# A change to a kernel

A Trainium2 kernel in raw Bass. Each change is traced through the code before it is run; then its result is given, and at the end why.

## The inputs

From the reference program:

~~~python
D_MODEL = 1024
BATCH = 1
SEQ = 256
DEPTH = 1
MEM_LEN = 256
DIFF_HEADS = 4
DIFF_HEAD_DIM = 64
DIFF_WIDTH = DIFF_HEADS * 2 * DIFF_HEAD_DIM
MOBA_HEADS = 8
MOBA_HEAD_DIM = 64
MOBA_WIDTH = MOBA_HEADS * MOBA_HEAD_DIM
MIX_WIDTH = DIFF_WIDTH + MOBA_WIDTH
MOBA_BLOCK = 256
MOBA_TOPK = 3
Q_BLOCK = 128
ROPE_THETA = 500000.0
ROT_DIM = 64 // 4
MEM_HEADS = 4
MEM_HEAD_DIM = D_MODEL // MEM_HEADS
N_EXPERTS = 32
TOP_K = 4
D_FF = D_MODEL
SWIGLU_ALPHA = 1.702
SWIGLU_LIMIT = 7.0
LN_EPS = 1e-5
RMS_EPS = 1e-5
DEEPNORM_ALPHA = (2.0 * DEPTH) ** 0.25
DEEPNORM_BETA = (8.0 * DEPTH) ** -0.25
kernel_name = "hybrid_diffattn_moba_memxattn_moe_deepnorm"
~~~

The reference program's inputs, by name, type and shape:

~~~text
x: float32 [1, 256, 1024]
mem: float32 [1, 256, 1024]
w_in: float32 [1, 1024, 3072]
diff_lambda_q1: float32 [1, 64]
diff_lambda_k1: float32 [1, 64]
diff_lambda_q2: float32 [1, 64]
diff_lambda_k2: float32 [1, 64]
diff_subln_g: float32 [1, 128]
w_mix_out: float32 [1, 1024, 1024]
ln1_g: float32 [1, 1024]
ln1_b: float32 [1, 1024]
mem_ln_g: float32 [1024]
mem_ln_b: float32 [1024]
w_mem_q: float32 [1, 1024, 1024]
w_mem_kv: float32 [1, 1024, 2048]
w_mem_o: float32 [1, 1024, 1024]
ln2_g: float32 [1, 1024]
ln2_b: float32 [1, 1024]
w_router: float32 [1, 1024, 32]
b_router: float32 [1, 32]
w_mlp1: float32 [1, 32, 1024, 2048]
b_mlp1: float32 [1, 32, 2048]
w_mlp2: float32 [1, 32, 1024, 1024]
b_mlp2: float32 [1, 32, 1024]
ln3_g: float32 [1, 1024]
ln3_b: float32 [1, 1024]
~~~

## The kernel

This version passes the check below. Parts that the changes do not touch are left out, as marked.

~~~python
from contextlib import ExitStack
import math
import numpy as np
import concourse.bass as bass
from concourse import mybir
F32 = mybir.dt.float32
F32R = mybir.dt.float32r
BF16 = mybir.dt.bfloat16
I32 = mybir.dt.int32
ALU = mybir.AluOpType
ACT = mybir.ActivationFunctionType
AX = mybir.AxisListType
ds = bass.ds
P = 128
D = 1024
S = 256
NT = S // P
KC = D // P
HD = 64
MAPS = 16
GROUP = 4
SEG = 3 * P
SCALE = HD ** -0.5
MEM_HEADS = 4
MEM_SCALE = (D // MEM_HEADS) ** -0.5
ROT = 8
E = 32
TOPK = 4
SLOTS = 64
# ... lines 30 to 33 left out
ALPHA = 2.0 ** 0.25
LAMBDA_INIT = 0.2
# ... lines 36 to 42 stand in the diff
BY_TILE = [(t, q) for t in range(NT) for q in range(2)]
BY_HALF = [(t, q) for q in range(2) for t in range(NT)]
C_ID, C_IOTA, C_HOT, C_MASK, C_COS, C_SIN, C_TRI = 0, 128, 192, 225, 609, 625, 641
C_KEPT, C_TRIG_END, C_END = 225, 641, 769
BLOCKS = [("in", b) for b in range(6)] + [("kv", 2), ("kv", 3), ("out", 0), ("out", 1), ("kv", 0), ("kv", 1),
# ... lines 48 to 65 left out
    plan, used, by_age = {}, [0] * 8, list(range(8))
# ... lines 67 to 79 left out
    take([("S", m) for m in range(6)] + tiles("mq"))
    take([("S", 6), ("S", 7)], without(tiles("mq")))
# ... lines 82 to 84 left out
    take([("S", m) for m in range(8, 14)] + tiles("vm", 1))
# ... lines 86 to 108 left out
def decoder_layer(nc, a):
    plan, bank_jobs = plan_banks()
    w_dram = {"in": a["w_in"][0], "kv": a["w_mem_kv"][0], "out": a["w_mix_out"][0],
              "q": a["w_mem_q"][0], "o": a["w_mem_o"][0]}
    with ExitStack() as ctx:
        def sb(name, shape, dt=F32):
            return ctx.enter_context(nc.sbuf_tensor(name, shape, dt))
        def sem(name):
            return ctx.enter_context(nc.semaphore(name))
        banks = [ctx.enter_context(nc.psum_tensor(f"bank{i}", [P, 512], F32)) for i in range(8)]
        live = sb("live", [P, 6144])
# ... lines 120 to 125 left out
        rT = live[:, 0:2048].rearrange("p (c n) -> p c n", c=KC)
# ... lines 127 to 130 left out
        lg = live[:, 2560:2560 + NT * E].rearrange("p (t e) -> p t e", t=NT)
        best = live[:, 2624:2624 + NT * 8].rearrange("p (t e) -> p t e", t=NT)
        route = live[:, 2640:2640 + 4 * NT * E].rearrange("p (a t e) -> p a t e", a=4, t=NT)
        mask_b = live[:, 2896:2896 + NT * E // 2].bitcast(BF16).rearrange("p (t e) -> p t e", t=NT)
        h2 = live[:, 4096:6144].rearrange("p (t n) -> p t n", t=NT)
        h_parts = live[:, 0:3072].bitcast(BF16).rearrange("p (t j n) -> p t j n", t=NT, j=3)
        x_e = live[:, 3072:3584].rearrange("p (c n) -> p c n", c=KC)
# ... lines 138 to 144 stand in the diff
        bias_parts, b2 = bias_home[0:96, :], bias_home[96:P, :].bitcast(F32)
        pick = sb("pick", [P, NT, SLOTS], BF16)
        ident_b = sb("ident_b", [P, P], BF16)
        hot = sb("hot", [96, SLOTS], BF16)
        turned_weights = sb("turned_weights", [P, S])
        const = sb("const", [P, C_KEPT])
        pos = sb("pos", [P, NT, E + 1])
        wt = sb("wt", [P, NT, E])
        stats = sb("stats", [P, 2, 2, 6])
        mv_ln = sb("mv_ln", [P, 8, 2])
        ln_s = sb("ln_s", [P, 8, 2])
        small = sb("small", [P, 16])
        half = small[:, 14:15]
# ... lines 158 to 162 left out
        mem_s = turned_weights[:, 128:160].rearrange("p (a h t) -> p a h t", a=4, h=MEM_HEADS)
        ident = const[:, C_ID:C_ID + P]
# ... lines 165 to 170 stand in the diff
        qT = at_place("qT", [P, 4, S], F32, 4)
        kT = at_place("kT", [P, 4, S], F32, 4, 4096)
# ... lines 173 to 183 left out
        gb = at_place("gb", [P, 2, D], F32, 21)
        h = at_place("h", [P, NT, D], F32, 22)
        last_gb = at_place("last_gb", [P, 2, D], F32, 2)
        last_hidT = at_place("last_hidT", [P, 512], F32, 4)
# ... lines 188 to 214 left out
        drained = [sem(f"bank_drained{i}") for i in range(8)]
        x_in, h_in = [sem(f"x_in{i}") for i in range(UNITS)], sem("h_in")
# ... lines 217 to 219 left out
        gb_in, last_gb_in = sem("gb_in"), sem("last_gb_in")
        small_in, bias_in, router_in, b2_in = sem("small_in"), sem("bias_in"), sem("router_in"), sem("b2_in")
        unit_in = [sem(f"unit_in{i}") for i in range(RAW)]
        high_ready, low_ready = sem("high_ready"), sem("low_ready")
        unit_used = sem("unit_used")
# ... lines 225 to 232 stand in the diff
        var_ready, rstd_ready, ln_ready = sem("var_ready"), sem("rstd_ready"), sem("ln_ready")
# ... lines 234 to 239 left out
        part_ready = [sem(f"part_ready{t}") for t in range(NT)]
        rest_ready = [sem(f"rest_ready{t}") for t in range(NT)]
        sweeps_ready = sem("sweeps_ready")
        first_half_in, piece_in = [sem(f"first_half_in{i}") for i in range(HALVES)], [sem(f"piece_in{i}") for i in range(HALVES)]
        up_used, down_used = sem("up_used"), sem("down_used")
        before_last_half_in, last_half_in = ([sem(f"{name}{u}") for u in range(2)] for name in ("before_last_half_in", "last_half_in"))
        hot_ready, hot_used = sem("hot_ready"), sem("hot_used")
        pick_ready, pick_w_ready = sem("pick_ready"), sem("pick_w_ready")
        gathered, x_e_ready = sem("gathered"), sem("x_e_ready")
        up_done, up_read = sem("up_done"), sem("up_read")
# ... lines 250 to 257 left out
        def bank_for(pe, *name):
            b, n = plan[name]
            if n:
                pe.wait_ge(drained[b], n)
            return banks[b]
# ... lines 263 to 266 left out
        def wait_filled(eng, *name):
            b, n = plan[name]
            eng.wait_ge(filled[b], n + 1)
            return banks[b]
# ... lines 271 to 276 left out
        def wait_unit_used(eng, u):
            blk, q = u // UNITS, u % UNITS
            if q < UNITS - 1:
                eng.wait_ge(unit_used, (UNITS - 1) * blk + q + 1)
            else:
                wait_filled(eng, *last_job[blk])
        def expert_src(e, k):
            if k < UPS:
                rows = a["w_mlp1"][0, ds(e, 1), 4 * P * k:4 * P * (k + 1), :]
                return rows.rearrange("a (p c) n -> p (a c n)", c=4)
            return a["w_mlp2"][0, ds(e, 1), :, :].rearrange("a (p c) n -> p (a c n)", c=8)
        def slot(at):
            return ring[:, 4 * at:4 * at + 4, :].rearrange("p a n -> p (a n)")
        def take_part(eng, part, t):
            eng.tensor_tensor(h2[:, t, :], h2[:, t, :], h_parts[:, t, part, :], ALU.subtract).then_inc(rest_ready[t], 1)
        block = ctx.enter_context(nc.Block())
        @block.sync
        def _(sp):
            def load_unit(u):
                tensor, cb = BLOCKS[u // UNITS]
                q = u % UNITS
# ... lines 298 to 301 left out
            def load_gains(gain, bias):
                sp.dma_start(gb[:, 0, :], row(gain)).then_inc(gb_in, 16)
                sp.dma_start(gb[:, 1, :], row(bias)).then_inc(gb_in, 16)
            for q in range(UNITS):
# ... lines 306 to 308 left out
                else:
                    for c, landed in enumerate((first_in, unit_in[0])):
                        sp.dma_start(w_raw[:, 0, c, :], w_dram["in"][P * c:P * (c + 1), 0:512]).then_inc(landed, 16)
# ... lines 312 to 318 left out
            def load_small():
# ... lines 320 to 323 left out
                sp.dma_start(router_in_rows[:, :, :], a["w_router"]).then_inc(router_in, 16)
# ... lines 325 to 331 stand in the diff
                    wait_filled(sp, "S", 15)
                    wait_drained(sp, "S", 15)
                    sp.wait_ge(folded_ready, 1)
                    sp.wait_ge(roped, 4)
                    sp.wait_ge(o_ready, 1)
                    sp.wait_ge(squared, 8)
                elif place == 6:
# ... lines 339 to 361 stand in the diff
                part = slice(8192 * half // 2, 8192 * (half + 1) // 2)
                sp.dma_start(slot(at)[:, part], expert_src(e, k)[:, part]).then_inc((piece_in if half else first_half_in)[at], 16)
            def load_up(e, before, parity):
                for k in range(UPS):
                    if k:
                        sp.wait_ge(up_done, before + 1)
                    else:
                        sp.wait_ge(up_used, before * 3 + 2)
                    load(e, k, 3 * parity + k)
            def load_up_halves(e, before, parity):
                for n in range(2 * UPS):
                    if n < 3:
                        sp.wait_ge(up_used, before * 3 + n + 1)
                    else:
                        sp.wait_ge(up_done, before + 1)
                    load_half(e, n // 2, 3 * parity + n // 2, n % 2)
            def load_down(e, before, parity):
                sp.wait_ge(down_done, before + 1)
                load(e, UPS, 3 * parity + UPS)
            def load_down_halves(e, before, parity):
                sp.wait_ge(down_used, before + 1)
# ... lines 383 to 392 stand in the diff
                if u == RAW + 1:
# ... lines 394 to 399 left out
                if u == 33:
                    sp.wait_ge(ln_ready, 4)
# ... lines 402 to 405 left out
                        sp.dma_start(bias_f[E * i:E * (i + 1), :], a["b_mlp1"][0]).then_inc(bias_in, 16)
# ... lines 407 to 417 stand in the diff
                    load_up(sp.snap(2 * i + parity + 4), sp.snap(2 * i + parity + 2), parity)
                    load_down(sp.snap(2 * i + parity + 3), sp.snap(2 * i + parity + 1), 1 - parity)
            sp.wait_ge(sweeps_ready, 1)
            sweeps = sp.value_load(sweeps_i[0:1, 0:1], min_val=1, max_val=S // SLOTS)
            more = sp.value_load(sweeps_i[0:1, 1:2], min_val=0, max_val=S // SLOTS - 1)
# ... lines 423 to 467 left out
            def step(ins):
                steps[0] += 1
                ins.then_inc(pool_step, 1)
                pool.wait_ge(pool_step, steps[0])
# ... lines 472 to 484 left out
        def _(pe):
# ... lines 486 to 706 left out
            project_rows(14, left_o, (("mo", 0, 0), ("mo", 0, 1)), mem_outputs)
# ... lines 708 to 719 stand in the diff
                for c in chunks:
                    if c % 4 == 0:
                        wait_drained(pe, "rT", t, c // 4)
                    mm = pe.matmul(b[:, 0:E], rT[:, c, P * t:P * (t + 1)], router_g[:, c, :],
                                   start=(c == 0), stop=(c == KC - 1))
# ... lines 725 to 755 stand in the diff
            pe.matmul(b[:, 0:E], tri_b[:, :], mask_b[:, 1, :], start=False, stop=True)
# ... lines 757 to 765 stand in the diff
                pe.wait_ge(drained[i], bank_jobs[i])
            def gather():
                for c in range(KC):
                    for n in range(6):
                        t, part = n // 3, n % 3
                        at = 4 * P * (c // 4) + c % 4
                        mm = pe.matmul(xg[:, SLOTS * c:SLOTS * (c + 1)], h_parts[:, t, part, at:at + 4 * P - 3:4],
                                       pick[:, t, :], start=(n == 0), stop=(n == 5))
                mm.then_inc(gathered, 1)
            def scatter(first=False, last=False):
                weights, rows_out = (last_back, last_y) if last else (back, y_e)
# ... lines 777 to 794 left out
            def add_down_bias(t):
                pe.wait_ge(wtT_ready, 1)
                pe.wait_ge(b2_in, 16)
                for g in range(2):
                    mm = pe.matmul(acc[t][g][:, :], wtT[:, P * t:P * (t + 1)], b2[:, 512 * g:512 * (g + 1)],
                                   start=False, stop=False)
                return mm
            def turn_picks(n):
                pe.wait_ge(pick_w_ready, n)
                for t in range(NT):
                    mm = pe.transpose(xg[:, P * t:P * (t + 1)], pick_w[:, t, :], ident)
                mm.then_inc(turned, 1)
            def turn_hidden(n, to):
                pe.wait_ge(hid_ready, n)
                for q in range(4):
                    mm = pe.transpose(to[:, P * q:P * (q + 1)], glu[:, q:512:4], ident)
# ... lines 811 to 817 stand in the diff
                    for g in range(2):
                        mm = pe.matmul(up[j][64 * g:64 * g + SLOTS, :], hot[:, :], columns(bias_parts, j, g),
                                       start=True, stop=False)
                        if first and j == 0 and g == 0:
                            mm.then_inc(turned, 1)
                mm.then_inc(hot_used, 1)
                def scatter_two_ago():
                    pe.wait_ge(y_ready, earlier[0])
                    pe.wait_ge(back_ready, earlier[1])
# ... lines 827 to 842 stand in the diff
                            mm = pe.matmul(up[j][64 * g:64 * g + SLOTS, :], x_e[:, k, :], columns(row, j, g),
# ... lines 844 to 849 stand in the diff
                        turn_weights()
                    if k == 3 and weights:
                        pe.wait_ge(wtT_ready, 1)
                    if k == 3 and earlier is not None:
                        turn_hidden(earlier[1], ty)
                        turn_picks(earlier[1])
                    if tokens and k % 2 and k < KC - 1:
                        add_tokens(k // 2)
                    if bias and k in (3, 5):
                        add_down_bias(k // 4)
            def gather_next(n):
# ... lines 861 to 874 stand in the diff
                        for g in range(2):
                            col = D * (4 * u + c) + 512 * g
                            mm = pe.matmul(to[64 * g:64 * g + SLOTS, :],
                                           stationary[:, P * c + 64 * u:P * c + 64 * u + SLOTS],
                                           slot(at)[:, col:col + 512],
                                           start=(u == 0 and c == 0), stop=(u == 1 and c == 3))
                    mm.then_inc(down_done if u else down_used, 1)
# ... lines 882 to 931 stand in the diff
        @block.scalar
        def _(act):
            def bias_part(i):
# ... lines 935 to 939 left out
                act.activation(bias_parts[rows, :], bias_f[rows, :], ACT.Copy)\
                    .then_inc(bias_cast if i < 2 else bias_split, 1)
            def copy_rows(name, dst, tiles):
                for t, q in tiles:
                    b = wait_filled(act, name, t, q)
                    act.activation(dst[:, 4 * q:4 * q + 4, P * t:P * (t + 1)],
                                   b[:, :].rearrange("p (c n) -> p c n", c=4), ACT.Copy).then_inc(drained_by(name, t, q), 1)
            units = [0]
            def split(count):
                for _ in range(count):
                    u = units[0]
                    units[0] += 1
                    act.wait_ge(unit_in[u % RAW], 16 * (u // RAW + 1))
                    if u >= SPLIT:
                        wait_unit_used(act, u - SPLIT)
                    act.activation(w_high[:, (u + 2) % SPLIT], w_raw[:, u % RAW], ACT.Copy).then_inc(high_ready, 1)
# ... lines 956 to 1091 left out
            copy_mem_probs(2)
            split_pair(1)
# ... lines 1094 to 1128 stand in the diff
            h_part(2, 0)
            h_part(2, 1)
            def sigmoids(n):
                act.wait_ge(glu_ready, n)
                act.activation(sig, glu, ACT.Sigmoid, scale=SW_ALPHA).then_inc(sig_ready, 1)
            def copy_hidden(n, src, dst):
                act.wait_ge(hid_turned, n)
                act.activation(dst, src, ACT.Copy).then_inc(hidT_ready, 1)
            def copy_result(n, src, dst):
                act.wait_ge(down_done, n)
                act.activation(dst, src, ACT.Copy).then_inc(y_ready, 1)
            sigmoids(1)
            act.wait_ge(gathered, 2)
# ... lines 1142 to 1180 left out
        def _(dve):
            steps = [0]
            def step(ins):
                steps[0] += 1
                ins.then_inc(dve_step, 1)
                dve.wait_ge(dve_step, steps[0])
            def copy_rows(name, dst, tiles):
                for t, q in tiles:
                    b = wait_filled(dve, name, t, q)
                    dve.tensor_copy(dst[:, 4 * q:4 * q + 4, P * t:P * (t + 1)],
                                    b[:, :].rearrange("p (c n) -> p c n", c=4)).then_inc(drained_by(name, t, q), 1)
            units, turns = [0], [0]
            def split(count):
                for _ in range(count):
                    u = units[0]
                    units[0] += 1
                    dve.wait_ge(high_ready, u + 1)
                    dve.tensor_tensor(w_low[:, u % RAW], w_raw[:, u % RAW], w_high[:, (u + 2) % SPLIT].bitcast(F32),
                                      ALU.subtract).then_inc(low_ready, 1)
# ... lines 1200 to 1203 left out
            def split_rows(name, dst, tiles):
                for t, q in tiles:
                    b = wait_filled(dve, name, t, q)
                    at = (slice(4 * q, 4 * q + 4), slice(P * t, P * (t + 1)))
# ... lines 1208 to 1211 left out
            def variance(n):
                step(dve.bn_aggr(mv_ln[:, n, :], stats[:, n % 2, :, :].rearrange("p a b -> p (a b)")))
                dve.tensor_scalar(ln_s[:, n, 0:1], mv_ln[:, n, 1:2], EPS / ALPHA ** 2 if n >= 6 else EPS, None, ALU.add).then_inc(var_ready, 1)
            def apply_norm(n, x, src, gb=gb):
                halves = [slice(0, 512), slice(512, D)]
                for q in range(2):
                    step(dve.scalar_tensor_tensor(out=x[:, halves[q]], in0=src[q], scalar=mv_ln[:, n, 0:1],
                                                  in1=gb[:, 0, halves[q]], op0=ALU.subtract, op1=ALU.mult))
                    if q == 0:
# ... lines 1221 to 1236 stand in the diff
                                         op0=ALU.mult, op1=ALU.add).then_inc(drained_by("lg", t), 1)
                wait_drained(dve, "lg", t)
                dve.wait_ge(rstd_ready, 4 + t + 1)
                step(dve.scalar_tensor_tensor(out=lg[:, t, :], in0=lg[:, t, :], scalar=ln_s[:, 4 + t, 1:2],
                                              in1=folded[:, 1, :], op0=ALU.mult, op1=ALU.add))
                step(dve.max(best[:, t, :], lg[:, t, :]))
                step(dve.memset(best[:, t, TOPK:8], 3e38))
                step(dve.match_replace(route[:, 0, t, :], best[:, t, :], lg[:, t, :], -BIG))
                dve.tensor_tensor(mask_b[:, t, :], route[:, 0, t, :], lg[:, t, :], ALU.not_equal).then_inc(mask_ready, 1)
            def place(t):
                b = wait_filled(dve, "rank", t)
                dve.wait_ge(mask_ready, t + 1)
                ins = dve.scalar_tensor_tensor(out=pos[:, t, 0:E], in0=b[:, 0:E], scalar=1.0, in1=mask_b[:, t, :],
                                               op0=ALU.add, op1=ALU.mult)
                if t == 0:
                    ins.then_inc(drained_by("rank", 0), 1)
                    wait_drained(dve, "rank", 0)
# ... lines 1254 to 1260 stand in the diff
                dve.scalar_tensor_tensor(out=x, in0=x, scalar=ALPHA, in1=b[:, :], op0=ALU.mult, op1=ALU.add)\
                    .then_inc(drained_by(name, cb, t), 1)
# ... lines 1263 to 1295 left out
                    dve.tensor_tensor(scores[:, g % 2, i, :], b[:, 0:SEG], mask, ALU.add).then_inc(drained_by("S", m), 1)
# ... lines 1297 to 1310 left out
            def mix_group(g):
# ... lines 1312 to 1319 left out
                for i, t, at in parts:
                    p0 = scores[:, g % 2, i, at]
                    last = dve.scalar_tensor_tensor(out=p0, in0=p0, scalar=recips[:, g, t, i:i + 1],
# ... lines 1323 to 1399 left out
            for t in range(NT):
                for j in range(4):
                    o = mem_o[:, t, P * j:P * (j + 1)]
                    last = dve.scalar_tensor_tensor(out=o, in0=o, scalar=rms[:, 2, 4 * t + j:4 * t + j + 1], in1=sub_g[:, :],
# ... lines 1404 to 1463 left out
            def copy_picks(to):
                dve.tensor_copy(to[:, :, :], banks[3][:, 0:S].rearrange("p (t n) -> p t n", t=NT)).then_inc(back_ready, 1)
            def mark(e):
                dve.tensor_copy(hot[:, :], const[0:96, ds(C_HOT + e, 1)].broadcast_to([96, SLOTS])).then_inc(hot_ready, 1)
            dve.wait_ge(bias_split, 1)
            mark(0)
# ... lines 1470 to 1503 stand in the diff
                step(dve.tensor_scalar(small[:, 8 + i:9 + i], small[:, 8:9], float(SLOTS * i), small[:, 7 + i:8 + i],
                                       ALU.is_gt, ALU.add))
            dve.tensor_copy(sweeps_i[:, 0:1], small[:, 11:12])
            step(dve.tensor_scalar(small[:, 13:14], small[:, 11:12], -1.0, None, ALU.add))
            dve.tensor_copy(sweeps_i[:, 1:2], small[:, 13:14]).then_inc(sweeps_ready, 1)
            dve.wait_ge(route_exp, 1)
            step(dve.tensor_tensor(route[:, 2], route[:, 2], route[:, 1], ALU.mult))
            step(dve.tensor_reduce(small[:, 2:4], route[:, 2], AX.X, ALU.add))
            step(dve.reciprocal(small[:, 4:6], small[:, 2:4]))
            for t in range(NT):
# ... lines 1514 to 1528 stand in the diff
                    nxt = dve.snap(now + 1)
                    dve.wait_ge(gathered, now)
# ... lines 1531 to 1536 left out
                    dve.wait_ge(up_done, now)
# ... lines 1538 to 1576 left out
def kernel(**inputs):
# ... lines 1578 to 1580 left out
    arrays, args = {}, {}
    for name in _INS:
# ... lines 1583 to 1586 left out
        args[name] = nc.dram_tensor(f"in_{name}", x.shape, mybir.dt.from_np(x.dtype), kind="ExternalInput").ap()
    for name in ("ln2_g", "ln2_b"):
        cols = np.ascontiguousarray(np.asarray(inputs[name])[0].reshape(KC, P).T)
        arrays[f"in_{name}_cols"] = cols
        args[name + "_cols"] = nc.dram_tensor(f"in_{name}_cols", cols.shape, F32, kind="ExternalInput").ap()
# ... lines 1592 to 1597 stand in the diff
    args["out"] = nc.dram_tensor("out", (1, S, D), F32, kind="ExternalOutput").ap()
    decoder_layer(nc, args)
    return _run(nc, [arrays], core_ids=[0]).results[0]["out"]
~~~

## The check

Each version is built for the chip and then run in the instruction-level simulator with its race detector on. The run must end, and the outputs must be finite and agree with the reference within bounds. A version can fail by a data race, a semaphore race, a deadlock, NaN or inf, wrong values, a read of memory that it has not written, or a refusal by the build. The simulator fills memory that was never written with NaN and refuses most reads of bytes that still belong to an earlier tile.

## Change 1, to the kernel above

~~~diff
--- before.py
+++ after.py
@@ -36,7 +36,8 @@
 BIG = 1e30
 UPS, HALVES = 2, 6
 NHALF = 2 * HALVES
-EARLY = {12: [0], 33: [2], 38: [4], 42: [6], 57: [8]}
+EARLY = {12: 0, 33: 2, 38: 4, 42: 6, 57: 8}
+EARLY_LOADS = [1, 1, 1, 1, 1, 2, 1, 1, 2, 2, 2, 1]
 UNITS = 4
 RAW = 8
 SPLIT = 6
@@ -138,7 +139,6 @@
         back = live[:, 3584:3840].rearrange("p (t n) -> p t n", t=NT)
         pick_w = live[:, 3840:4096].rearrange("p (t n) -> p t n", t=NT)
         pick_first = live[:, 3840:3968].rearrange("p (t n) -> p t n", t=NT)
-        first_rows = live[:, 1536:2048]
         y_e, glu, hidT, lin = (live[:, 4096 + 512 * i:4608 + 512 * i] for i in range(4))
         sig = y_e
         bias_home = sb("bias_home", [P, 2 * FF], BF16)
@@ -165,6 +165,7 @@
         iota = const[:, C_IOTA:C_IOTA + SLOTS]
         ring = sb("ring", [P, 2 * NHALF, 2048])
         ring_at = nc.sbuf_base - (2 * NHALF) * 8192
+        token_cols = sb("token_cols", [P, 2, KC])
         def at_place(name, shape, dt, place, skip=0):
             return nc.alloc_sbuf_tensor_at(name, shape, dt, offset=ring_at + 8192 * place + skip)
         qk_raw = at_place("qk_raw", [P, NT, 2, 512], F32, 3)
@@ -225,8 +226,9 @@
         left_high = sem("left_high")
         bias_split = sem("bias_split")
         sums_ready, folded_ready = sem("sums_ready"), sem("folded_ready")
-        first_ready, x_half_ready = sem("first_ready"), sem("x_half_ready")
-        first_summed, first_low_half, first_high_half = sem("first_summed"), sem("first_low_half"), sem("first_high_half")
+        first_ready, x_even, x_odd = sem("first_ready"), sem("x_even"), sem("x_odd")
+        minus_ready, centred, token_cols_in = sem("minus_ready"), sem("centred"), sem("token_cols_in")
+        early_in, first_used, third_in = [sem(f"early_in{i}") for i in range(NHALF)], sem("first_used"), sem("third_in")
         wt_ready, wt_turned, wtT_ready = sem("wt_ready"), sem("wt_turned"), sem("wtT_ready")
         bias_cast, bias_rest = sem("bias_cast"), sem("bias_rest")
         pool_step, dve_step = sem("pool_step"), sem("dve_step")
@@ -325,7 +327,7 @@
                 for i, name in enumerate(("ln2_g", "ln2_b")):
                     sp.dma_start(cols2[:, i, :], a[name + "_cols"]).then_inc(router_in, 16)
                 sp.dma_start(b_router[:, :], row(a["b_router"])).then_inc(router_in, 16)
-            def free_place(place):
+            def free_places(place):
                 if place == 2:
                     wait_filled(sp, "Tmk", 1)
                 elif place == 4:
@@ -339,23 +341,21 @@
                     wait_filled(sp, "PVT", 3)
                 elif place == 8:
                     wait_filled(sp, "kmT", 1, 3)
-                elif place == 12:
-                    wait_unit_used(sp, 63)
                 elif place == 10:
+                    sp.wait_ge(bias_split, 1)
+                elif place == 11:
                     wait_filled(sp, "PM", 3)
-                    sp.wait_ge(bias_split, 1)
-                elif place == 14:
-                    wait_unit_used(sp, 59)
-                elif place == 18:
-                    wait_unit_used(sp, 61)
-                elif place == 16:
-                    wait_unit_used(sp, 63)
-                elif place == 20:
-                    wait_unit_used(sp, 63)
-                    sp.wait_ge(ln_ready, 12)
                 elif place == 22:
                     sp.wait_ge(h1_moved, NT)
                     sp.wait_ge(tables_moved, 2)
+                elif place in (14, 18):
+                    wait_unit_used(sp, 59)
+                elif place in (16, 19):
+                    wait_unit_used(sp, 61)
+                elif place in (12, 17, 20):
+                    wait_unit_used(sp, 63)
+                elif place == 21:
+                    sp.wait_ge(ln_ready, 12)
             def load(e, k, at):
                 sp.dma_start(slot(at), expert_src(e, k)).then_inc(piece_in[at], 16)
             def load_half(e, k, at, half):
@@ -383,10 +383,11 @@
                 load_half(e, UPS, 3 * parity + UPS, 0)
                 sp.wait_ge(down_done, before + 1)
                 load_half(e, UPS, 3 * parity + UPS, 1)
-            def prefetch(places):
-                for place in places:
-                    free_place(place)
-                    load_half(place // 12, place % 12 // 4, place // 4, place // 2 % 2)
+            def prefetch(place, count=2):
+                free_places(place)
+                part = slice(2048 * (place % 4), 2048 * (place % 4 + count))
+                sp.dma_start(slot(place // 4)[:, part], expert_src(place // 12, place % 12 // 4)[:, part])\
+                    .then_inc(early_in[place // 2], 16)
             for u in range(RAW, UNITS * len(BLOCKS)):
                 wait_unit_used(sp, u - RAW)
                 load_unit(u)
@@ -407,11 +408,33 @@
                 if u == 56:
                     sp.wait_ge(ln_ready, 8)
                     load_gains(a["ln2_g"], a["ln2_b"])
-                prefetch(EARLY[u] if u in EARLY else [])
-            prefetch([10, 22, 14, 18, 12, 16, 20])
+                if u in EARLY:
+                    prefetch(EARLY[u])
+                if u == 59:
+                    prefetch(10, 1)
+            sp.dma_start(token_cols[:, :, :], a["ln2_token_cols"]).then_inc(token_cols_in, 16)
+            prefetch(11, 1)
+            prefetch(22)
+            prefetch(14)
+            prefetch(18, 1)
+            prefetch(16, 1)
+            prefetch(19, 1)
+            prefetch(12)
+            prefetch(17, 1)
+            prefetch(20, 1)
+            for quarter, used, landed in ((0, first_used, third_in), (1, up_used, first_half_in[0])):
+                sp.wait_ge(used, 1)
+                part = slice(2048 * quarter, 2048 * (quarter + 1))
+                sp.dma_start(slot(0)[:, part], expert_src(2, 0)[:, part]).then_inc(landed, 16)
+            sp.wait_ge(up_used, 2)
+            load_half(2, 0, 0, 1)
+            prefetch(21, 1)
+            sp.wait_ge(up_used, 3)
+            load_half(2, 1, 1, 0)
+            sp.wait_ge(up_done, 1)
+            load_half(2, 1, 1, 1)
             sp.dma_start(b2[:, :], a["b_mlp2"][0]).then_inc(b2_in, 16)
-            for e in range(2, 4):
-                load_up_halves(e, e - 2, e - 2)
+            load_up_halves(3, 1, 1)
             load_down(2, 0, 0)
             with sp.Fori(0, E // 2 - 4) as i:
                 for parity in range(2):
@@ -708,12 +731,6 @@
             def turn_sums(t, q):
                 wait_drained(pe, "mo", q, t)
                 turn_rows("rT", h2, t, q)
-            def between(c):
-                if c == 2:
-                    turn_sums(0, 0)
-                    turn_sums(1, 0)
-                elif c == 5:
-                    turn_sums(0, 1)
             pe.wait_ge(tables_moved, 2)
             def logits(t, chunks):
                 b = bank_for(pe, "lg", t)
@@ -725,31 +742,26 @@
                 if chunks[-1] == KC - 1:
                     mm.then_inc(filled_by("lg", t), 1)
             def gather_first(t):
-                for i in range(2):
-                    for q in range(2):
-                        at = 512 * q + S * i
-                        mm = pe.matmul(banks[3 + 4 * i][64 * q:64 * q + SLOTS, 0:S], pick_first[:, t, :], h2[:, t, at:at + S],
-                                       start=(t == 0), stop=(t == 1))
+                for c in range(KC):
+                    at = 4 * P * (c // 4) + c % 4
+                    mm = pe.matmul(banks[3][:, SLOTS * c:SLOTS * (c + 1)], h2[:, t, at:at + 4 * P - 3:4], pick_first[:, t, :],
+                                   start=(t == 0 and c == 0), stop=(t == 1 and c == KC - 1), skip_group_check=True)
                 return mm
-            def turn_first():
-                pe.wait_ge(first_low_half, 1)
-                pe.wait_ge(first_high_half, 1)
-                for i in range(4):
-                    mm = pe.transpose(banks[3][:, P * i:P * (i + 1)], first_rows[:, i:512:4], ident)
-                mm.then_inc(gathered, 1)
+            def between(c):
+                if c == 2:
+                    turn_sums(0, 0)
+                    turn_sums(1, 0)
+                elif c == 3:
+                    turn_sums(0, 1)
+                elif c == 6:
+                    logits(0, range(0, 4))
             project_rows(15, left_o, (("mo", 1, 0), ("mo", 1, 1)), by_tile=True, between=between)
-            logits(0, range(0, 2))
+            logits(0, range(4, KC))
             turn_sums(1, 1)
-            logits(0, range(2, KC))
             logits(1, range(KC))
             b = bank_for(pe, "rank", 0)
             pe.wait_ge(mask_ready, 1)
             pe.matmul(b[:, 0:E], tri_b[:, :], mask_b[:, 0, :], start=True, stop=True).then_inc(filled_by("rank", 0), 1)
-            pe.wait_ge(drained[3], bank_jobs[3])
-            pe.wait_ge(first_ready, 1)
-            pe.wait_ge(ln_ready, 10)
-            bank_for(pe, "Y", 1, 1)
-            gather_first(0)
             b = bank_for(pe, "rank", 1)
             pe.wait_ge(mask_ready, 2)
             pe.matmul(b[:, 0:E], ones_b[:, :], mask_b[:, 0, :], start=True, stop=False)
@@ -757,9 +769,12 @@
             pe.matmul(b[:, E:2 * E], ones_b[:, :], mask_b[:, 0, :], start=True, stop=False)
             pe.matmul(b[:, E:2 * E], ones_b[:, :], mask_b[:, 1, :], start=False, stop=True)\
                 .then_inc(filled_by("rank", 1), 1)
-            pe.wait_ge(first_ready, 2)
-            pe.wait_ge(ln_ready, 12)
-            gather_first(1).then_inc(first_summed, 1)
+            pe.wait_ge(drained[3], bank_jobs[3])
+            for t in range(NT):
+                pe.wait_ge(first_ready, t + 1)
+                pe.wait_ge(centred, t + 1)
+                mm = gather_first(t)
+            mm.then_inc(gathered, 1)
             up, ty, xg = banks[0:2], banks[2], banks[3]
             acc = [[banks[4 + 2 * t + g] for g in range(2)] for t in range(NT)]
             for i in range(2):
@@ -811,7 +826,10 @@
                 mm.then_inc(hid_turned, 1)
             def columns(rows, j, g):
                 return rows[:, 1024 * j:1024 * (j + 1)].rearrange("p (m a n) -> p m a n", a=2, n=8)[:, :, g, :]
-            def up_stage(n, at, loads, first_loads=None, earlier=None, first=False, first_sum=False, weights=False, bias=False, tokens=False, scatter_first=False):
+            def wait_early(half):
+                pe.wait_ge(early_in[half], 16 * EARLY_LOADS[half])
+            def up_stage(n, at, loads=None, first_loads=None, earlier=None, first=False, first_sum=False, weights=False, bias=False,
+                         tokens=False, scatter_first=False, early=False, quarter_in=None):
                 pe.wait_ge(hot_ready, n)
                 pe.wait_ge(up_read, n)
                 for j in range(2):
@@ -827,16 +845,24 @@
                     scatter(first=first_sum)
                 if scatter_first:
                     scatter_two_ago()
-                if first:
-                    turn_first()
-                pe.wait_ge(x_half_ready if first else x_e_ready, n)
+                if not first:
+                    pe.wait_ge(x_e_ready, n)
                 for k in range(KC):
-                    if k % 4 == 0 and first_loads:
-                        pe.wait_ge(first_half_in[at + k // 4], first_loads)
-                    if k % 4 == (2 if first_loads else 0):
-                        pe.wait_ge(piece_in[at + k // 4], loads)
-                    if first and k == 4:
-                        pe.wait_ge(x_e_ready, 1)
+                    if early:
+                        if k % 2 == 0:
+                            wait_early(2 * at + k // 2)
+                    else:
+                        if k == 0 and quarter_in is not None:
+                            pe.wait_ge(quarter_in, 16)
+                        elif k == (0 if quarter_in is None else 1) or k == 4:
+                            if first_loads:
+                                pe.wait_ge(first_half_in[at + k // 4], first_loads)
+                        if k % 4 == (2 if first_loads else 0):
+                            pe.wait_ge(piece_in[at + k // 4], loads)
+                    if first and k % 2:
+                        pe.wait_ge(x_odd, k // 2 + 1)
+                    elif first:
+                        pe.wait_ge(x_even if k < KC - 2 else x_e_ready, k // 2 + 1 if k < KC - 2 else 1)
                     for j in range(2):
                         for g in range(2):
                             row = slot(at + k // 4)[:, 2 * FF * (k % 4):2 * FF * (k % 4 + 1)]
@@ -844,6 +870,8 @@
                                            start=False, stop=(k == KC - 1))
                     if k % 2:
                         mm.then_inc(up_used if k < KC - 1 else up_done, 1)
+                    elif first and k == 0:
+                        mm.then_inc(first_used, 1)
                     if k == 1 and earlier is not None and earlier[0] is not None and not scatter_first:
                         scatter_two_ago()
                     if k == 1 and weights:
@@ -861,14 +889,16 @@
                 pe.wait_ge(pick_ready, n)
                 pe.wait_ge(back_ready, n)
                 gather()
-            def down_stage(n, at, loads, to, first_loads=None, stationary=hidT, between=None, halves=(None, None)):
+            def down_stage(n, at, loads, to, first_loads=None, stationary=hidT, between=None, halves=(None, None), early=False):
                 pe.wait_ge(hidT_ready, n)
                 for u in range(2):
                     for c in range(4):
                         if c == 0 and halves[u] is not None:
                             pe.wait_ge(halves[u], 16)
                         if c == (0 if halves[u] is None else 2):
-                            if first_loads and u == 0:
+                            if early:
+                                wait_early(2 * at + u)
+                            elif first_loads and u == 0:
                                 pe.wait_ge(first_half_in[at], first_loads)
                             else:
                                 pe.wait_ge(piece_in[at], loads)
@@ -882,50 +912,50 @@
                     if u == 0 and between:
                         between()
             ups, downs = [3 * parity for parity in range(2)], [3 * parity + UPS for parity in range(2)]
-            up_stage(1, ups[0], 16, 16, first=True)
+            up_stage(1, ups[0], first=True, early=True)
             pe.wait_ge(drained[2], bank_jobs[2])
             for t in range(NT):
                 pe.wait_ge(part_ready[t], 3)
             gather_next(1)
-            up_stage(2, ups[1], 16, 16, earlier=(None, 1), weights=True)
+            up_stage(2, ups[1], earlier=(None, 1), weights=True, early=True)
             gather_next(2)
-            down_stage(1, downs[0], 16, ty, 16)
-            up_stage(3, ups[0], 32, 32, earlier=(1, 2), first_sum=True)
+            down_stage(1, downs[0], None, ty, early=True)
+            up_stage(3, ups[0], 16, 16, earlier=(1, 2), first_sum=True, quarter_in=third_in)
             gather_next(3)
-            down_stage(2, downs[1], 16, ty, 16)
-            up_stage(4, ups[1], 32, 32, earlier=(2, 3), bias=True)
+            down_stage(2, downs[1], None, ty, early=True)
+            up_stage(4, ups[1], 16, 16, earlier=(2, 3), bias=True)
             gather_next(4)
-            down_stage(3, downs[0], 32, ty)
+            down_stage(3, downs[0], 16, ty)
             pe.wait_ge(sweeps_ready, 1)
             more = pe.value_load(sweeps_i[0:1, 1:2], min_val=0, max_val=S // SLOTS - 1)
             with pe.Fori(0, pe.snap(more * (E // 2) + (E // 2 - 4))) as i:
                 for parity in range(2):
                     n = pe.snap(2 * i + (5 + parity))
                     two_ago, one_ago = pe.snap(2 * i + (3 + parity)), pe.snap(2 * i + (4 + parity))
-                    up_stage(n, ups[parity], pe.snap(16 * i + 48), earlier=(two_ago, one_ago))
+                    up_stage(n, ups[parity], pe.snap(16 * i + 32), earlier=(two_ago, one_ago))
                     gather_next(n)
-                    down_stage(one_ago, downs[1 - parity], pe.snap(16 * i + (48 if parity else 32)), ty)
+                    down_stage(one_ago, downs[1 - parity], pe.snap(16 * i + (32 if parity else 16)), ty)
             of_end = [pe.snap(more * E + (E - i)) for i in range(6)]
-            loads = pe.snap(more * (8 * E) + 8 * E)
-            up_stage(of_end[3], ups[0], pe.snap(loads - 16), 48, earlier=(of_end[5], of_end[4]), tokens=True)
+            loads = pe.snap(more * (8 * E) + (8 * E - 16))
+            up_stage(of_end[3], ups[0], pe.snap(loads - 16), 32, earlier=(of_end[5], of_end[4]), tokens=True)
             gather_next(of_end[3])
-            down_stage(of_end[4], downs[1], pe.snap(loads - 32), ty, 32)
-            up_stage(of_end[2], ups[1], pe.snap(loads - 16), 48, earlier=(of_end[4], of_end[3]))
+            down_stage(of_end[4], downs[1], pe.snap(loads - 32), ty, 16)
+            up_stage(of_end[2], ups[1], pe.snap(loads - 16), 32, earlier=(of_end[4], of_end[3]))
             gather_next(of_end[2])
-            down_stage(of_end[3], downs[0], pe.snap(loads - 16), ty, 32)
-            up_stage(of_end[1], ups[0], loads, 64, earlier=(of_end[3], of_end[2]))
+            down_stage(of_end[3], downs[0], pe.snap(loads - 16), ty, 16)
+            up_stage(of_end[1], ups[0], loads, 48, earlier=(of_end[3], of_end[2]))
             gather_next(of_end[1])
-            down_stage(of_end[2], downs[1], pe.snap(loads - 16), ty, 48)
-            up_stage(of_end[0], ups[1], loads, 64, earlier=(of_end[2], of_end[1]), scatter_first=True)
+            down_stage(of_end[2], downs[1], pe.snap(loads - 16), ty, 32)
+            up_stage(of_end[0], ups[1], loads, 48, earlier=(of_end[2], of_end[1]), scatter_first=True)
             pe.wait_ge(back_ready, of_end[0])
             turn_picks(of_end[0])
-            down_stage(of_end[1], downs[0], loads, ty, 48, between=lambda: turn_hidden(of_end[0], up[0]),
+            down_stage(of_end[1], downs[0], loads, ty, 32, between=lambda: turn_hidden(of_end[0], up[0]),
                        halves=before_last_half_in)
             def scatter_before():
                 pe.wait_ge(y_ready, of_end[1])
                 pe.wait_ge(back_ready, of_end[0])
                 scatter()
-            down_stage(of_end[0], downs[1], loads, up[1], 64, last_hidT, between=scatter_before, halves=last_half_in)
+            down_stage(of_end[0], downs[1], loads, up[1], 48, last_hidT, between=scatter_before, halves=last_half_in)
             pe.wait_ge(y_ready, of_end[0])
             pe.wait_ge(back_ready, pe.snap(more * E + (E + 1)))
             scatter(last=True)
@@ -1094,35 +1124,39 @@
             copy_mem_probs(3)
             split_pair(2)
             split_pair(3)
-            split(4)
-            assert units[0] == UNITS * len(BLOCKS)
             for t in range(NT):
                 act.activation(h2[:, t, :], h[:, t, :], ACT.Copy).then_inc(h1_moved, 1)
             act.wait_ge(folded_ready, 1)
             act.activation(late_tables, tables_early[:, :, :], ACT.Copy).then_inc(tables_moved, 1)
             act.activation(ranks_late[:, :, :], ranks_early[:, :, :], ACT.Copy).then_inc(tables_moved, 1)
-            copy_rows("rT", rT, [(0, 0), (1, 0), (0, 1), (1, 1)])
+            split(4)
+            assert units[0] == UNITS * len(BLOCKS)
+            def centre(t):
+                act.wait_ge(minus_ready, t + 1)
+                act.activation(h2[:, t, :], h2[:, t, :], ACT.Identity, bias=small[:, 6 + t:7 + t]).then_inc(centred, 1)
+            copy_rows("rT", rT, [(0, 0), (1, 0), (0, 1)])
+            centre(0)
+            copy_rows("rT", rT, [(1, 1)])
+            centre(1)
             def h_part(part, t):
                 if part:
                     act.wait_ge(rest_ready[t], part)
                 else:
                     act.wait_ge(ln_ready, 8 + 2 * (t + 1))
-                    wait_filled(act, "lg", 1)
                 act.activation(h_parts[:, t, part, :], h2[:, t, :], ACT.Copy)\
                     .then_inc(part_ready[t], 1)
             def take_tokens():
                 act.activation(x_e[:, :, :], banks[3][:, :].rearrange("p (c n) -> p c n", c=KC), ACT.Copy).then_inc(x_e_ready, 1)
-            h_part(0, 0)
-            act.wait_ge(first_summed, 1)
-            act.activation(first_rows[:, 0:S], banks[3][:, 0:S], ACT.Copy).then_inc(first_low_half, 1)
-            act.wait_ge(gathered, 1)
-            for q in range(2):
-                act.activation(x_e[:, 4 * q:4 * q + 4, :], banks[3][:, :].rearrange("p (c a n) -> p a c n", c=4, a=2)[:, q, :, :],
-                               ACT.Copy).then_inc(x_e_ready if q else x_half_ready, 1)
             act.wait_ge(best_ready, 1)
             for t in range(NT):
                 last = act.activation(route[:, 2, t, :], lg[:, t, :], ACT.Exp, bias=small[:, t:t + 1], scale=1.0)
             last.then_inc(route_exp, 1)
+            act.wait_ge(token_cols_in, 16)
+            act.wait_ge(gathered, 1)
+            for c in range(0, KC, 2):
+                act.activation(x_e[:, c, :], banks[3][:, SLOTS * c:SLOTS * (c + 1)], ACT.Identity, bias=token_cols[:, 1, c:c + 1],
+                               scale=token_cols[:, 0, c:c + 1]).then_inc(x_even if c < KC - 2 else x_e_ready, 1)
+            h_part(0, 0)
             h_part(0, 1)
             h_part(1, 0)
             h_part(1, 1)
@@ -1221,16 +1255,11 @@
                         dve.wait_ge(rstd_ready, n + 1)
                     dve.scalar_tensor_tensor(out=x[:, halves[q]], in0=x[:, halves[q]], scalar=ln_s[:, n, 1:2],
                                              in1=gb[:, 1, halves[q]], op0=ALU.mult, op1=ALU.add).then_inc(ln_ready, 1)
-            def centre(t, q):
+            def normalise(t, q):
                 x = h2[:, t, 512 * q:512 * (q + 1)]
-                wait_filled(dve, "rT", t, q)
-                step(dve.scalar_tensor_tensor(out=x, in0=x, scalar=mv_ln[:, 4 + t, 0:1], in1=gb[:, 0, 512 * q:512 * (q + 1)],
-                                              op0=ALU.subtract, op1=ALU.mult))
-            def stretch(t, q):
-                x = h2[:, t, 512 * q:512 * (q + 1)]
-                dve.wait_ge(rstd_ready, 4 + t + 1)
-                dve.scalar_tensor_tensor(out=x, in0=x, scalar=ln_s[:, 4 + t, 1:2], in1=gb[:, 1, 512 * q:512 * (q + 1)],
-                                         op0=ALU.mult, op1=ALU.add).then_inc(ln_ready, 1)
+                step(dve.scalar_tensor_tensor(out=x, in0=x, scalar=ln_s[:, 4 + t, 1:2], in1=gb[:, 0, 512 * q:512 * (q + 1)],
+                                              op0=ALU.mult, op1=ALU.mult))
+                dve.tensor_tensor(x, x, gb[:, 1, 512 * q:512 * (q + 1)], ALU.add).then_inc(ln_ready, 1)
             def token_logits(t):
                 b = wait_filled(dve, "lg", t)
                 dve.scalar_tensor_tensor(out=lg[:, t, :], in0=folded[:, 0, :], scalar=small[:, 6 + t:7 + t], in1=b[:, 0:E],
@@ -1254,7 +1283,8 @@
                 else:
                     step(ins)
             def choose_first(t):
-                dve.tensor_scalar(pick_first[:, t, :], iota, pos[:, t, 0:1], None, ALU.is_equal).then_inc(first_ready, 1)
+                dve.tensor_scalar(pick_first[:, t, :], iota, pos[:, t, 0:1], ln_s[:, 4 + t, 1:2], ALU.is_equal, ALU.mult)\
+                    .then_inc(first_ready, 1)
             def residual(name, cb, t, h=h):
                 b = wait_filled(dve, name, cb, t)
                 x = h[:, t, 512 * cb:512 * (cb + 1)]
@@ -1470,34 +1500,33 @@
             dve.memset(small[:, 12:13], 0.0).then_inc(up_read, 1)
             dve.wait_ge(h1_moved, NT)
             first_halves(4, "mo", h2)
-            dve.wait_ge(gb_in, 96)
             for t in range(NT):
                 residual("mo", 1, t, h2)
                 wait_drained(dve, "mo", 1, t)
                 step(half_stats(4 + t, 1, h2[:, t, 512:1024]))
                 variance(4 + t)
-                dve.tensor_scalar(small[:, 6 + t:7 + t], mv_ln[:, 4 + t, 0:1], -1.0, None, ALU.mult)
-                centre(t, 0)
-                if t == 0:
-                    stretch(0, 0)
-                    centre(0, 1)
-                    stretch(0, 1)
-            centre(1, 1)
+                dve.tensor_scalar(small[:, 6 + t:7 + t], mv_ln[:, 4 + t, 0:1], -1.0, None, ALU.mult).then_inc(minus_ready, 1)
+                dve.wait_ge(minus_ready, t + 1)
             dve.wait_ge(tables_moved, 2)
             token_logits(0)
-            stretch(1, 0)
+            token_logits(1)
             place(0)
             choose_first(0)
-            token_logits(1)
-            stretch(1, 1)
             place(1)
             choose_first(1)
             dve.tensor_scalar(small[:, 0:NT], best[:, :, 0], -1.0, None, ALU.mult).then_inc(best_ready, 1)
             step(dve.tensor_tensor(route[:, 1], route[:, 0], lg[:, :, :], ALU.not_equal))
-            dve.wait_ge(first_summed, 1)
-            dve.tensor_copy(first_rows[:, S:2 * S], banks[7][:, 0:S]).then_inc(first_high_half, 1)
             b = wait_filled(dve, "rank", 1)
             dve.tensor_reduce(small[:, 8:9], b[:, E:2 * E], AX.X, ALU.max).then_inc(drained_by("rank", 1), 1)
+            dve.wait_ge(token_cols_in, 16)
+            dve.wait_ge(gathered, 1)
+            for c in range(1, KC, 2):
+                dve.tensor_scalar(x_e[:, c, :], banks[3][:, SLOTS * c:SLOTS * (c + 1)], token_cols[:, 0, c:c + 1],
+                                  token_cols[:, 1, c:c + 1], ALU.mult, ALU.add).then_inc(x_odd, 1)
+            dve.wait_ge(gb_in, 96)
+            for t in range(NT):
+                for q in range(2):
+                    normalise(t, q)
             wait_drained(dve, "rank", 1)
             step(dve.tensor_scalar(small[:, 9:10], small[:, 8:9], float(SLOTS), 1.0, ALU.is_gt, ALU.add))
             for i in (2, 3):
@@ -1514,15 +1543,14 @@
                 last = dve.tensor_scalar(wt[:, t, 0:E], route[:, 2, t, :], small[:, 4 + t:5 + t], 1.0 / ALPHA, ALU.mult, ALU.mult)
             last.then_inc(wt_ready, 1)
             step(dve.tensor_scalar(pos[:, :, E:E + 1], pos[:, :, 0:1], -float(SLOTS), None, ALU.add))
-            dve.wait_ge(gathered, 1)
             for part in range(2):
                 for t in range(NT):
                     dve.wait_ge(part_ready[t], part + 1)
                     take_part(dve, part, t)
-            for t in range(NT):
-                dve.wait_ge(part_ready[t], 3)
             dve.wait_ge(sweeps_ready, 1)
             sweeps = dve.value_load(sweeps_i[0:1, 0:1], min_val=1, max_val=S // SLOTS)
+            for t in range(NT):
+                dve.wait_ge(part_ready[t], 3)
             with dve.Fori(0, sweeps) as s:
                 with dve.Fori(0, E) as e:
                     now = dve.snap(s * E + e + 1)
@@ -1592,6 +1620,9 @@
     cols = np.ascontiguousarray(np.asarray(inputs["x"])[0].reshape(S, KC, P).transpose(2, 1, 0))
     arrays["in_x_cols"] = cols
     args["x_cols"] = nc.dram_tensor("in_x_cols", cols.shape, F32, kind="ExternalInput").ap()
+    cols = np.stack([np.asarray(inputs[name])[0].reshape(2, P, 4).transpose(1, 0, 2).reshape(P, KC) for name in ("ln2_g", "ln2_b")], axis=1)
+    arrays["in_ln2_token_cols"] = np.ascontiguousarray(cols)
+    args["ln2_token_cols"] = nc.dram_tensor("in_ln2_token_cols", cols.shape, F32, kind="ExternalInput").ap()
     c = shape_constants()
     arrays["in_const"] = c
     args["const"] = nc.dram_tensor("in_const", c.shape, F32, kind="ExternalInput").ap()
~~~

### Trace

1. Hunks in order.
   - `EARLY` becomes scalars; `EARLY_LOADS` is new; `first_rows` goes; `token_cols` [P,2,8] is added.
   - Semaphores `x_even`, `x_odd`, `minus_ready`, `centred`, `token_cols_in`, `early_in[12]`, `first_used`, `third_in` replace four others.
   - SP: `free_places` and `prefetch` work by single ring places; expert 2's up weights arrive by quarter and half.
   - PE: `between` is re-timed; `gather_first` builds the transposed tokens directly in bank 3; stage waits and load constants change.
   - ACT: `split(4)` moves after the h copy; `centre` is new; even chunks of `x_e` leave bank 3.
   - DVE: `normalise` replaces centre/stretch; odd chunks of `x_e` leave bank 3.
   - Host: `ln2_token_cols`.

2. `ring_at` uses `nc.sbuf_base` on the line before `token_cols`, so is it still the ring's start? Yes. The space sum is tight: live 24576, ring 196608, bias_home 4096, then 256+256+128+1024+900+264+256+96+64+64+64 = 3372, giving 228652 of 229376 bytes. Adding 64 leaves 660 before alignment, the DMA scratch and any other reserve, and the left-out lines 158 to 162. These lines cannot be summed, and nothing printed shows an overflow.

3. Early loads. A place is 8192 bytes, or 2048 fp32, a quarter of a slot. Loads by index place//2: places 0, 2, 4, 6, 8 give one each for indices 0–4; 10 and 11 give two for 5; 12 gives one for 6; 14 one for 7; 16 and 17 two for 8; 18 and 19 two for 9; 20 and 21 two for 10; 22 one for 11. `EARLY_LOADS` reads the same. PE waits for indices 0–3 in stage 1, 6–9 in stage 2, 4–5 and 10–11 in the two down stages. Waiting for the full sum is the rule for unordered DMAs that share a semaphore.

4. Place release. `(u + 2) % SPLIT` puts units 58,59 in high slots 0,1, units 60,61 in 2,3 and 62,63 in 4,5. That fits places 18, 19, 20 waiting on units 59, 61, 63. Slots u % 8 fit 14, 16, 17 the same way. `gb` is 8192 bytes at place 21, released by `ln_ready` 12. The bases of the unit buffers and the owners of 10 and 11 are in left-out lines.

5. SP waits for `bias_split` at u = 59, before units 60–63 are loaded. Can that lock? The printed tail of ACT has no bias part between `copy_mem_probs(2)` and the final `split(4)`, so the bias work precedes its need for unit 60. DVE cannot make ACT's bias work wait for `high_ready` 61 without locking the old order too. It closes.

6. ACT waits for `folded_ready` before `split(4)`. Place 4 already makes SP wait for `folded_ready` at u = 38, before later units load, so it cannot depend on units 60–63. The h copy now precedes the last split waits; earlier owners of live 4096:6144 are in left-out lines.

7. Expert 2. `first_used` rises after k=0, releasing quarter 0; `up_used` 1 releases quarter 1, 2 releases half 1 of slot 0, 3 releases the first half of slot 1, and `up_done` 1 the rest. Stage 3 waits `third_in` 16 at k=0, `first_half_in[0]` 16 at k=1, `piece_in[0]` 16 at k=2, `first_half_in[1]` at k=4, `piece_in[1]` at k=6. All are reached.

8. Later constants. Expert 4 makes `piece_in[0]` 32, matching `16 * i + 32` at i=0. Expert 3's down makes `piece_in[5]` 16, matching parity 0. With more=0 slot 0 receives experts 2 to 30, 15 loads, 240 = 8·32−16. At i=11, parity 0, n=27 waits 208, the 13th load, for expert 26. The end's 32, 48, 16 and 32 each drop one load of 16. These agree.

9. PE re-timing. `logits(0, range(0, 4))` at c=6 needs rT (0,0), which ACT copies after `split(4)`. Those splits need units no later than 57 used, from block 14, which PE has finished. `logits(0, range(4, KC))` waits for rT (0,1); ACT copies it before `centre(0)`. `turn_sums(1,1)` follows, then ACT copies it. The bank of `lg` is in left-out `plan_banks`.

10. Centring. `minus_ready` t+1 follows `step(half_stats)` and `variance`, so DVE's reads of h2 are over. `centre(0)` follows the copies of rT (0,0) and (0,1), which follow PE's transposes. PE's gather waits `centred` t+1. DVE writes h2 in `normalise` after `gathered`, so that read is over. `ln_s` is ready through `token_logits`' wait on `rstd_ready`.

11. Arithmetic. Picked rstd·(h−mean), then times g plus b, equals the former normalised row. Host column (p, 4q+r) is entry 512q+4p+r, and the gather's `at` with step 4 picks that same entry. An empty slot holds b instead of 0, but its pick weight is zero. The 16 matmuls write bank 3 with `start` only at t=0, c=0: the PSUM page says this clears the bank's bits, later columns overwrite, and t=1 adds. Values close.

12. `h_part(0, 0)` lost its wait on `lg` 1, and writes over rT at live 0:512. ACT has waited for `gathered` 1, whose matmul follows the logits on PE. `h_part(2, 1)` covers lg, best and route, gated by `rest_ready` after DVE's last route use. Both close.

13. Draining bank 3. ACT does `act.wait_ge(gathered, 1)` and reads `banks[3][:, SLOTS * c:...]` for c = 0, 2, 4, 6. DVE does `dve.wait_ge(gathered, 1)` and reads the same bank for c = 1, 3, 5, 7. Chunk 0 is columns 0–63, chunk 1 columns 64–127; all eight fill one 2 KiB bank on all 128 partitions. Is there an order between the two engines? `x_even` and `x_odd` are waited for only by PE. `token_cols_in` releases both alike. No wait on either side names the other, so one PE increment releases two streams of four reads.

14. Disjoint columns do not help: the Trainium skill's PSUM page states that ScalarE and VectorE reading one bank × quadrant at the same time collide, reads against reads included, even at different columns. The old code avoided this: `banks[3 + 4 * i]` put the halves in banks 3 and 7, ACT reading one and DVE the other. That separation is gone.

15. Can other work always keep the reads apart? Before the wait ACT has the two Exp activations; DVE has the rank reduction. Neither depends on the other's bank 3 reads, and both can be finished before `gathered`. The overlap is therefore open.

16. Weighing: load counts, quarters, centring and the x_e handshakes agree. The fault found is the unordered ACT and DVE access to bank 3 in step 13. The forecast is a PSUM bank conflict; the main doubt is whether the detector counts two reads, along with the left-out layout lines.

Verdict before the run: it fails with a data race (chance of passing: 42 in 100).

### Result

The version failed with a data race.

~~~text
PsumBankConflict: PSUM bank conflict (core 0): Activation READ(bank3) and the earlier DVE READ(bank3) both use PSUM bank 3, partitions 0-31, and nothing orders them: the earlier instruction is DVE instruction #302 and engine Activation is only synchronized with DVE instructions through #296.
Prior Instruction I-4632 : DVE TensorScalarPtr out=[dt.float32@live_set+3520:[[6144, 128], [1, 64]]] in=[dt.float32@bank3_set+448:[[512, 128], [1, 64]], dt.float32@token_cols_set+7:[[16, 128], [1, 1]], dt.float32@token_cols_set+15:[[16, 128], [1, 1]]] op0=AluOpType.mult reverse0=False op1=AluOpType.add reverse1=False apply_transpose=False is_tensor_scalar_addr=False is_scalar_tensor_tensor=False is_tensor_tensor_scan=False negate_second_output=False  update:S[x_odd]++1
Current Instruction I-3971 : ACT Activation wait:S[gathered]>=1 out=[dt.float32@live_set+3072:[[6144, 128], [1, 64]]] in=[dt.float32@bank3_set:[[512, 128], [1, 64]], dt.float32@token_cols_set+8:[[16, 128], [1, 1]], dt.float32@token_cols_set:[[16, 128], [1, 1]], 0] func=ActivationFunctionType.Identity  update:S[x_even]++1
~~~

## Trying a fix

Steps 13 to 15 found this. I-3971 is the ACT read of chunk 0 at `bank3_set`; I-4632 is the DVE read of chunk 7 at column 448, instruction #302 against #296 synchronized. Odd chunks move to bank 7, as the old code separated the engines.

~~~diff
--- before.py
+++ after.py
@@ -745,6 +745,6 @@
                 for c in range(KC):
                     at = 4 * P * (c // 4) + c % 4
-                    mm = pe.matmul(banks[3][:, SLOTS * c:SLOTS * (c + 1)], h2[:, t, at:at + 4 * P - 3:4], pick_first[:, t, :],
-                                   start=(t == 0 and c == 0), stop=(t == 1 and c == KC - 1), skip_group_check=True)
+                    mm = pe.matmul(banks[3 + 4 * (c % 2)][:, SLOTS * c:SLOTS * (c + 1)], h2[:, t, at:at + 4 * P - 3:4], pick_first[:, t, :],
+                                   start=(t == 0 and c < 2), stop=(t == 1 and c >= KC - 2), skip_group_check=True)
                 return mm
             def between(c):
@@ -771,4 +771,5 @@
                 .then_inc(filled_by("rank", 1), 1)
             pe.wait_ge(drained[3], bank_jobs[3])
+            bank_for(pe, "Y", 1, 1)
             for t in range(NT):
                 pe.wait_ge(first_ready, t + 1)
@@ -1522,5 +1523,5 @@
             dve.wait_ge(gathered, 1)
             for c in range(1, KC, 2):
-                dve.tensor_scalar(x_e[:, c, :], banks[3][:, SLOTS * c:SLOTS * (c + 1)], token_cols[:, 0, c:c + 1],
+                dve.tensor_scalar(x_e[:, c, :], banks[7][:, SLOTS * c:SLOTS * (c + 1)], token_cols[:, 0, c:c + 1],
                                   token_cols[:, 1, c:c + 1], ALU.mult, ALU.add).then_inc(x_odd, 1)
             dve.wait_ge(gb_in, 96)
~~~

ACT reads only bank 3 and DVE only bank 7. Each bank gets one start, and its later columns overwrite at t=0 and add at t=1. The restored wait for `("Y", 1, 1)` frees bank 7, and PE waits for all four `x_odd` increments before stage 2. SBUF use is unchanged. The remaining risk is a second fault behind the first, in left-out lines that own the ring places or in the new semaphores. Chance of passing: 77 in 100.

The patched version passed the check.

The run confirms that even chunks in bank 3 and odd chunks in bank 7 satisfy the detector and keep the outputs within bounds; the patched version was not run on a chip. It cures the fault and keeps the two drains free to overlap. It gives up bank 3 as the sole home, and PE now waits for bank 7 as well. That the wait for `("Y", 1, 1)` is the one that frees bank 7 rests on the left-out lines of `plan_banks`; the printed support is that the code before the change made the same wait before it wrote `banks[7]`. A DVE wait for `x_e_ready` before its loop would also order the reads, at the cost of that overlap; it was not run.

## Why change 1 failed

The rule that decides the case is on the Trainium skill's PSUM page: two engines on one bank × quadrant need an order, reads against reads and disjoint columns included. A shared wait on the producer gives none. Before the change, ACT copied from bank 3 and DVE from `banks[7][:, 0:S]`, after PE's wait through `bank_for(pe, "Y", 1, 1)`.

A chip would be harmed whenever the reads overlap: the page measures error 1004 and wrong data for such readers. On a chip: not run.

The trace in hindsight. Steps 13 and 14 decided it and hold. Step 15 rightly left the overlap open. The result settles the doubt in step 16 whether two reads count: they do.

Recounted and agreeing: `EARLY_LOADS` in step 3, the 240 and 208 in step 8, the 228652 bytes in step 2. Steps 2, 4, 6 and 9 rested partly on left-out lines, and step 5 partly on inference about left-out ACT and DVE work. The patched version passed with those parts unchanged, so the check found no second fault in them.

To carry over. When a change splits the draining of one matmul result between ScalarE and VectorE, check that the two engines read different PSUM banks or quadrants, or that one waits for the other; disjoint columns and a shared wait on the producer order nothing between them.
